# A change to a kernel

A Trainium2 kernel in raw Bass. Each change is traced through the code before it is run; then its result is given, and at the end why.

## The inputs

From the reference program:

~~~python
D_MODEL = 1024
BATCH = 1
SEQ = 256
DEPTH = 2
N_META = 16
BLOCK = 128
PAD = BLOCK - N_META
MLA_HEADS = 8
MLA_NOPE = 64
MLA_ROPE = 32
MLA_QK = MLA_NOPE + MLA_ROPE
MLA_V = 64
Q_LORA = 384
KV_LORA = 256
ROPE_BASE = 10000.0
FOX_HEADS = 8
FOX_DIM = 64
CONV_WIDTH = 3
D_FF = 4 * D_MODEL
EPS = 1e-6
NEG = -1e30
N_EVEN = (DEPTH + 1) // 2
N_ODD = DEPTH // 2
ATTN_SPLITS = (Q_LORA, KV_LORA, MLA_ROPE, FOX_HEADS * FOX_DIM, FOX_HEADS * FOX_DIM, FOX_HEADS * FOX_DIM, FOX_HEADS)
ATTN_IN = Q_LORA + KV_LORA + MLA_ROPE + 3 * FOX_HEADS * FOX_DIM + FOX_HEADS
MIX_OUT = MLA_HEADS * MLA_V + FOX_HEADS * FOX_DIM
N_MIXERS = 2
N_ATTN_LAYERS = (DEPTH + 1) // 2
N_MLSTM_LAYERS = DEPTH // 2
DA_HEADS = 8
DA_HEAD_DIM = 64
DA_V_DIM = 2 * DA_HEAD_DIM
DA_PROJ = 3 * DA_HEADS * 2 * DA_HEAD_DIM
Q_BLOCK = 128
REL_BUCKETS = 32
REL_MAX_DIST = 128
ML_HEADS = 4
ML_V_DIM = D_MODEL // ML_HEADS
ML_QK_DIM = ML_V_DIM // 2
ML_CHUNK = 64
CONV_WIDTH_2 = 4
D_FF_2 = 4 * D_MODEL
def setup_inputs(seed=0):
    out = dict(first_inputs(seed))
    for name, value in second_inputs(seed + 1).items():
        if name != "x":
            out[name + "_2"] = value
    return out
def setup_inputs(seed=0):
    import zlib
    import numpy as np
    out = dict(_drawn_inputs(seed))
    spreads = {}
    factors = {'g_mix': 3.331,
     'g_mlp': 3.057,
     'g_cq': 8.0,
     'g_ckv': 8.0,
     'g_q_mla': 8.0,
     'g_k_mla': 8.0,
     'g_q_fox': 8.0,
     'g_k_fox': 8.0,
     'b_forget': 64.0,
     'attn_lambda_q1_2': 200.0,
     'attn_lambda_k1_2': 3.395,
     'attn_lambda_q2_2': 23.208,
     'mlstm_norm_2': 13.216,
     'mlstm_b_i_2': 200.0,
     'mlstm_conv_b_2': 200.0,
     'mlstm_head_norm_2': 128.321,
     'rel_bias_2': 4.664,
     'attn_norm_2': 8.0,
     'attn_lambda_k2_2': 8.0,
     'attn_subln_2': 8.0,
     'mlp_norm_2': 8.0,
     'mlstm_conv_w_2': 4.613}
    for name, (base, spread) in spreads.items():
        noise = np.random.default_rng([zlib.crc32(name.encode()), seed]).standard_normal(out[name].shape)
        drawn = base * np.exp(spread * noise) if base else spread * noise
        out[name] = __import__('jax').numpy.asarray(drawn.astype(out[name].dtype))
    for name, factor in factors.items():
        out[name] = (out[name] * factor).astype(out[name].dtype)
    return out
~~~

## The kernel

This version passes the check below. Parts that the changes do not touch are left out, as marked.

~~~python
from contextlib import ExitStack
import concourse.bass as bass
from concourse import mybir
F32 = mybir.dt.float32
F32R = mybir.dt.float32r
ALU = mybir.AluOpType
ACT = mybir.ActivationFunctionType
P = 128
D = 1024
KB = D // P
N_META, SEQ = 16, 256
T = N_META + SEQ
HALO = N_META - 2
# ... lines 14 to 22 left out
NOPE, ROPE, QK, DV = 64, 32, 96, 64
Q_LORA, KV_LORA = 384, 256
CQB, CKVB = Q_LORA // P, KV_LORA // P
FOX = 64
COL_KPE = Q_LORA + KV_LORA
COL_FQ = COL_KPE + ROPE
COL_FLOG = COL_FQ + 3 * HEADS * FOX
S = SEQ
# ... lines 31 to 105 left out
VEC_A = [("g_mix", 16, P), ("g_mlp", 16, P), ("g_cq", CQB, P), ("g_ckv", CKVB, P), ("conv_w", 24, P),
         ("g_q_mla", 1, QK), ("g_k_mla", 1, QK), ("g_q_fox", 1, FOX), ("g_k_fox", 1, FOX), ("b_forget", 1, HEADS)]
# ... lines 108 to 116 left out
def build(nc, d, out):
# ... lines 118 to 133 left out
    FULL, HALOED, LAST = (0, T), (HALO, T - HALO), (N_META, S)
# ... lines 135 to 140 left out
    with ExitStack() as ctx:
# ... lines 142 to 179 left out
        with ExitStack() as s:
            aq, ak = sb("aq", [P, HEADS, T], F32, s), sb("ak", [P, HEADS, T], F32, s)
            az = sb("az", [P, N_Z, NT * TQ], F32, s)
# ... lines 183 to 188 left out
            bd, gqs = sb("bd", [P, P], F32, s), sb("gqs", [P, 16], F32, s)
# ... lines 190 to 219 left out
        names = """w_hi w_lo w_used psum_read const_in x_in lam_in_s x_right warm w_half w_first w_first_lo rel_in rel_mm rel_read rel_out mask_in rel_spread bias_in m_rt_mm m_rtok m_vread row_out row_in rows_in
            relu_done dn_scaled out_half cs_ready const_set pool_set h_ready x_hi x_ready sq_ready acc_ready norm_mm norm_ln norm_read rstd_ready
# ... lines 222 to 228 left out
        Z = {n: sem(n) for n in names}
# ... lines 230 to 291 left out
        def va(name, k=0, lo=0, hi=P):
            return vec_a[lo:hi, row_a[name] + k:row_a[name] + k + 1]
        def vb(name, k=0, lo=0, hi=P):
            return vec_b[lo:hi, row_b[name] + k:row_b[name] + k + 1]
# ... lines 296 to 372 left out
        def _(sp):
# ... lines 374 to 399 left out
            half = HEADS * FOX // 2
            fq, fk, fv = (COL_FQ + n * HEADS * FOX for n in range(3))
# ... lines 402 to 438 left out
        def _(act):
            A = nc.scalar.activation
            def split_hi(b, i=0, per=8):
                if b >= n_blocks:
                    return
                g = blocks[b][1]
                act.wait_ge(raw_ready[g % RAW], i * (16 * (per // 2 // RAW)) + 16 * (g // RAW + 1))
                if b >= RING:
                    act.wait_ge(w_used, i * per + (b - RING + 1))
                A(part_view(whi, b), raw_view(b), ACT.Copy).then_inc(w_hi, 1)
# ... lines 449 to 462 left out
            def norm(n, tok):
                rms(n, rstd, D, tok[1], Z["rstd_ready"], n + 1)
# ... lines 465 to 481 left out
            def out_proj(stage, n, tok):
                for j in range(KB):
                    if j < KB - 1:
                        split_hi(B[stage] + j + RING)
                    residual(n, j, tok, (psum_read, O[stage] + j + 1))
                split_hi(B[stage] + KB - 1 + RING)
            def mlp(m, tok):
                up, dn, c0 = f"up{m}", f"dn{m}", FB * m
                def up_blocks(i):
                    for j in range(8):
                        if m:
                            split_hi(B[up] + j + RING + (8 * i if isinstance(i, int) else 0), 0 if isinstance(i, int) else i, 8)
# ... lines 494 to 497 left out
                        else:
# ... lines 499 to 502 left out
                            split_hi(B[up] + j + RING + (8 * i if isinstance(i, int) else 0), 0 if isinstance(i, int) else i, 8)
# ... lines 504 to 508 left out
                norm(2 * m + 1, tok)
                if m == 3:
                    for j in range(FB):
                        split_hi(B[dn] + j + RING)
# ... lines 513 to 516 left out
                with act.Fori(0, 2) as i:
                    for j in range(16):
                        if j < 15:
                            split_hi(B[dn] + j + RING, i, 16)
                        if j % 8 >= 6:
                            o = 2 * (j // 8) + j % 8 - 6
                            residual(2 * m + 2, o, tok, (Z["h_ready"], 8 * m + o + 1), i)
                    split_hi(B[dn] + 15 + RING, i, 16)
            def out_square(c, a):
                act.wait_ge(Z["out_y"], TS * c + a + 1)
                if 2 * c + a:
                    act.wait_ge(Z["out_sq"], TS * c + a)
                A(o_sq[:, :], o_tok[:, a, o_cols(c)], ACT.Square, accum_out=o_sums[:, a, c:c + 1]).then_inc(Z["out_sq"], 1)
            nc.scalar.preload_act_table_set("natural_log_exp_and_others")
            act.dma_start(vecs[:, 0:P + na + nb], d["vecs"]).then_inc(Z["const_in"], 16)
            act.dma_start(rel_in[:, :], d["rel_in"]).then_inc(Z["rel_in"], 16)
            def x_high(k):
                act.wait_ge(Z["x_in" if k < KB // 2 else "x_right"], 16)
                A(at(xh, k, FULL), at(h, k, FULL), ACT.Copy, scale=gain(0, k)).then_inc(Z["x_hi"], 1)
            def x_square(k):
                act.wait_ge(Z["acc_ready"], max(k, 1))
                A(sq[:, k % 2, 0:T], at(h, k, FULL), ACT.Square).then_inc(Z["sq_ready"], 1)
            def first_hi(b, half):
                act.wait_ge(raw_ready[0] if half else Z["w_half"], 16)
                A(half_view(part_view(whi, b), half), half_view(raw_view(b), half), ACT.Copy).then_inc(w_hi if half else Z["w_first"], 1)
            act.wait_ge(Z["const_in"], 16)
            for half, ks in enumerate((range(6), range(6, KB))):
                for k in ks:
                    x_high(k)
                for b in range(2):
                    first_hi(b, half)
            for k in range(KB):
# ... lines 549 to 556 stand in the diff
            act.dma_start(rel_dram, rel_rows).then_inc(Z["rel_out"], 16)
            act.wait_ge(Z["rel_mm"], 1)
# ... lines 559 to 565 stand in the diff
                    act.wait_ge(Z["hss"], u - 3)
                A(asq[:, u % 4, :], a_z(z_in(FOX_J[u]))[:, 0:T], ACT.Square).then_inc(Z["hsq_ready"], 1)
            def mla_square(v):
                rows = QK if v % 4 < 2 else NOPE
                if v % 2:
                    act.wait_ge(w_used, B["a_uq0"] + v // 2 + 1)
                else:
                    act.wait_ge(Z["a_half"], v // 2 + 1)
                A(asq[0:rows, v % 4, :], PS[0:rows, a_bank(O["a_uk"] + v), 0:T], ACT.Square).then_inc(Z["hsq_ready"], 1)
            def head_rstd(u):
                fox = u < HEADS
                act.wait_ge(Z["hss"], u + 1)
                if u >= 4:
                    act.wait_ge(Z["hnorm"], u - 3)
                A(ars[:, u % 4, :], PS[:, MISC, 0:T], ACT.Ln, bias=eps[:, 0:1] if fox else 0.0,
                  scale=1.0 / FOX if fox else 1.0 / QK).then_inc(Z["hln"], 1)
                act.wait_ge(Z["hln"], u + 1)
                A(ars[:, u % 4, :], ars[:, u % 4, :], ACT.Exp, scale=-0.5).then_inc(Z["hrs"], 1)
            def a_values(e):
                act.wait_ge(Z["vt_t"], e + 1)
                A(vtok[:, :, e * P:(e + 1) * P], PS[0:TQ, SIDE, 0:NT * P].rearrange("p (i c) -> p i c", i=NT), ACT.Copy)\
                    .then_inc(Z["vt_ev"], 1)
            def a_exp(n):
                hd, i, t0, rows, w = a_tile(n)
                act.wait_ge(Z["a_max"], n + 1)
                if n >= 3:
                    act.wait_ge(Z["a_t"], n - 2)
                A(a_e[0:rows, n % 3, 0:w], a_sm[0:rows, n % 2, 0:w], ACT.Exp, bias=a_st[0:rows, 1, n:n + 1], scale=-1.0,
                  accum_out=a_st[0:rows, 2, n:n + 1]).then_inc(Z["a_exp"], 1)
            for j in range(A_LEAD):
                if 6 <= j:
                    head_rstd(j - 6)
                if j == A_LEAD - 1:
                    act.wait_ge(Z["pool_set"], 10)
                    a_exp(0)
                if j >= 4:
                    split_hi(B["a_in"] + j + RING)
                if j in FOX_J:
                    fox_square(FOX_J.index(j))
                if j in (8, 10):
                    a_values((j - 8) // 2)
                if j == 5:
                    act.wait_ge(Z["fg_abs"], 1)
                    A(fgate[:, 2, :], fgate[:, 1, :], ACT.Exp, scale=-1.0).then_inc(Z["fg_ln"], 1)
                    act.wait_ge(Z["fg_ln"], 1)
# ... lines 611 to 617 stand in the diff
                v = n - 14
                if 0 <= v < N_MLA:
                    mla_square(v)
                if 0 < n + 1 < N_A:
                    a_exp(n + 1)
                if n >= 8 and (n - 8) % (2 * NT) == 0:
                    p = (n - 8) // (2 * NT)
                    act.wait_ge(Z["a_ot"], p + 1)
                    A(at(yh, (p + 4) % 8, FULL), PS[:, SIDE, 0:T], ACT.Copy).then_inc(Z["y_hi"], 1)
                if n == 14:
                    act.wait_ge(Z["c_sum"], 3)
                    A(asq[QK:QK + 1, 0:2, :], PS[QK:QK + 1, MISC, 0:T].unsqueeze(1).broadcast_to((1, 2, T)), ACT.Identity,
                      bias=eps[QK:QK + 1, 2:3], scale=EPS * QK / Q_LORA).then_inc(Z["c_row"], 1)
                if n - 1 in V_PE:
                    a_values(V_PE[n - 1])
                if n == -1:
                    head_rstd(7)
                for half in range(2):
                    if n - 1 - half in USED:
                        split_hi_half(USED[n - 1 - half] + RING, half)
                j = 12 + n // 2
                if 2 <= n <= 12 and n % 2 == 0:
                    act.wait_ge(psum_read, j + 1)
                    if j in LATENT:
                        c = LATENT[j]
                        g = va("g_cq", c) if c < CQB else va("g_ckv", c - CQB)
                        A(at(ch, c, FULL), a_z(z_in(j))[:, 0:T], ACT.Copy, scale=g).then_inc(Z["c_hi"], 1)
                        act.wait_ge(Z["rel_out"], 16)
                        A(LATENT_SQ[c], a_z(z_in(j))[:, 0:T], ACT.Square).then_inc(Z["c_sq"], 1)
                    else:
                        A(kpe[NOPE:QK, 2, :], kpe[NOPE:QK, 0, :], ACT.Square).then_inc(Z["c_sq"], 1)
# ... lines 649 to 655 left out
            for q in range(KB):
                if q in (2, 5):
                    split_hi(B["a_om"] + q // 4 + RING)
                residual(1, q, HALOED, (psum_read, O["a_om"] + q + 1), squared=q < 4)
            split_hi(B["a_om"] + 2 + RING)
            for q in range(4, 6):
                square(1, q, HALOED)
            split_hi(B["a_om"] + 3 + RING)
# ... lines 664 to 668 left out
            norm(2, HALOED)
            for j in range(3 * KB):
                f = j % KB
                split_hi(B["c_in"] + j + RING)
                if KB <= j < 2 * KB:
                    act.wait_ge(psum_read, O["c_in"] + j + 1)
                    A(cy[:, f, :], gg[:, f, 0:S], ACT.Copy, scale=va("conv_w", f)).then_inc(Z["cc_w0"], 1)
# ... lines 676 to 684 left out
            norm(4, LAST)
# ... lines 686 to 723 left out
            for s in range(D_STEPS):
# ... lines 725 to 732 left out
                if s < D_STEPS - 1 and s != 4:
                    split_hi(B["d_in"] + s + RING)
# ... lines 735 to 744 left out
                if s == 4:
                    split_hi(B["d_in"] + s + RING)
# ... lines 747 to 762 left out
            split_hi(B["d_in"] + D_STEPS - 1 + RING)
            out_proj("d_out", 5, LAST)
            mlp(2, LAST)
            norm(6, LAST)
# ... lines 767 to 834 left out
            for j in range(M_LAST):
# ... lines 836 to 858 left out
                split_hi(B["m_in"] + j + RING)
# ... lines 860 to 875 left out
            split_hi(B["m_in"] + 22 + RING)
# ... lines 877 to 882 left out
            split_hi(B["m_in"] + 23 + RING)
# ... lines 884 to 889 left out
            split_hi(B["m_in"] + 24 + RING)
# ... lines 891 to 909 left out
        def _(dve):
            V = nc.vector
            steps = [0]
            def step(ins):
                steps[0] += 1
                ins.then_inc(Z["dve_step"], 1)
                dve.wait_ge(Z["dve_step"], steps[0])
# ... lines 917 to 920 left out
            def refine(idx, r, width, count):
# ... lines 922 to 924 left out
                step(mul(t, t, r))
                step(V.tensor_scalar(t, t, -0.5 / width, 1.5, ALU.mult, ALU.add))
                step(mul(r, r, t))
            def norm(n, tok, squared=False):
                dve.wait_ge(Z["rstd_ready"], n + 1)
                refine(n, rstd, D, tok[1])
                if squared:
                    step(mul(rstd2[:, 0:tok[1]], rstd[:, 0:tok[1]], rstd[:, 0:tok[1]]))
            def split_lo(b, i=0, per=8):
                if b >= n_blocks:
                    return
                dve.wait_ge(w_hi, i * per + (b + 1))
                V.tensor_tensor(part_view(wlo, b), raw_view(b), f32(part_view(whi, b)), ALU.subtract).then_inc(w_lo, 1)
            def split_lo_half(b, half):
                dve.wait_ge(w_hi, b + 1)
                ins = V.tensor_tensor(half_view(part_view(wlo, b), half), half_view(raw_view(b), half),
# ... lines 941 to 950 left out
            def out_proj(stage, n, tok):
# ... lines 952 to 960 left out
                for j in range(KB - 1):
                    add(j)
                    if j < KB - 2:
                        split_lo(B[stage] + j + RING)
# ... lines 965 to 968 left out
                for b in (KB - 2, KB - 1):
                    split_lo(B[stage] + b + RING)
            def mlp(m, tok):
                up, dn, c0 = f"up{m}", f"dn{m}", FB * m
                def up_blocks(i):
# ... lines 974 to 978 left out
                    for j in range(8):
# ... lines 980 to 986 left out
                        split_lo(B[up] + j + RING + (8 * i if isinstance(i, int) else 0), 0 if isinstance(i, int) else i, 8)
# ... lines 988 to 993 left out
                norm(2 * m + 1, tok, True)
                if m == 3:
                    for j in range(FB):
                        split_lo(B[dn] + j + RING)
# ... lines 998 to 1016 left out
                with dve.Fori(0, 2) as i:
                    for j in range(16):
# ... lines 1019 to 1032 left out
                        if j % 8 < 6:
                            split_lo(B[dn] + j + RING, i, 16)
                        else:
                            low_part(2 * m + 2, o, tok, i)
                        if j % 8 == 7:
                            split_lo(B[dn] + j - 1 + RING, i, 16)
                            split_lo(B[dn] + j + RING, i, 16)
# ... lines 1040 to 1044 left out
                                src[:, :, c:c + 32]).then_inc(Z["out_tr"], 1)
            def out_tile(c, a):
                if c == 0:
                    dve.wait_ge(w_used, B["dn3"] + 16)
                else:
                    dve.wait_ge(Z["out_sum"], a + 1)
                stt(o_tok[:, a, o_cols(c)], PS[:, o_bank(c, a), :], o_st[:, 0, a:a + 1], h_tok[:, a, o_cols(c)], ALU.mult, ALU.add)\
                    .then_inc(Z["out_y"], 1)
            def out_gained(c, a):
                dve.wait_ge(Z["out_y"], TS * c + a + 1)
                mul(o_out[:, a, o_cols(c)], o_tok[:, a, o_cols(c)], o_gain[:, o_cols(c)]).then_inc(Z["out_g"], 1)
            V.memset(eps[:, 0:1], EPS).then_inc(Z["const_set"], 1)
            V.memset(eps[:, 1:2], 1e-37).then_inc(Z["const_set"], 1)
            V.memset(eps[:, 2:3], EPS * EPS * QK).then_inc(Z["const_set"], 1)
            V.memset(ones[:, :], 1.0).then_inc(Z["const_set"], 1)
            dve.wait_ge(Z["const_set"], 4)
            V.tensor_copy(wlo[RING - 1][:, 0:2 * P].rearrange("p (a c) -> p a c", a=2), ones[:, :].unsqueeze(1).broadcast_to((P, 2, P)))\
                .then_inc(Z["const_set"], 1)
            for n in range(2):
                V.memset(tmp[:, n, :], 0.0).then_inc(Z["hid_ready"], 1)
            def first_lo(b, half):
                dve.wait_ge(w_hi if half else Z["w_first"], b + 1)
                V.tensor_tensor(half_view(part_view(wlo, b), half), half_view(raw_view(b), half),
                                f32(half_view(part_view(whi, b), half)), ALU.subtract).then_inc(w_lo if half else Z["w_first_lo"], 1)
            for half, ks in enumerate((range(6), range(6, KB))):
                for k in ks:
                    low_part(0, k, FULL)
                for b in range(2):
                    first_lo(b, half)
            split_lo(2)
            dve.wait_ge(Z["warm"], 1)
# ... lines 1076 to 1082 stand in the diff
                V.tensor_tensor_reduce(out=lam_tmp[:, n, :], in0=lam_in[:, 2 * n, :], in1=lam_in[:, 2 * n + 1, :], scale=1.0,
# ... lines 1084 to 1093 stand in the diff
                dve.wait_ge(Z["hrs"], u + 1)
                for e in range(2):
                    half = slice(FOX * e, FOX * e + FOX)
                    ins = stt((aq, ak)[k][0:FOX, 2 * a + e, :], z[half, 0:T], gqs[half, 2 * k:2 * k + 1], ars[half, u % 4, :],
                              ALU.mult, ALU.mult)
                ins.then_inc(Z["hnorm"], 1)
            def mla_norm(v):
                hd, r, z = 2 * (v // 4) + v % 2, ars[:, v % 4, :], a_z(z_mla(v))
                dve.wait_ge(Z["hrs"], HEADS + v + 1)
                dve.wait_ge(psum_read, O["a_uk"] + v + 1)
                if v % 4 < 2:
                    mul(aq[:, hd, :], z[:, 0:T], r).then_inc(Z["hnorm"], 1)
                else:
                    mul(ak[NOPE:P, hd, :], kpe[NOPE:P, 0, :], r[NOPE:P, :])
                    mul(ak[0:NOPE, hd, :], z[0:NOPE, 0:T], r[0:NOPE, :]).then_inc(Z["hnorm"], 1)
            def mla_read(v):
                dve.wait_ge(Z["hsq_ready"], HEADS + v + 1)
                if v in (1, 2):
                    dve.wait_ge(Z["vt_t"], v + 2)
                if v == 0 or v >= 8:
                    dve.wait_ge(Z["hnorm"], max(v + 1, HEADS))
                if v == 3:
                    dve.wait_ge(Z["c_sq"], 6)
                    dve.wait_ge(Z["c_lo"], 5)
                if v >= 10:
                    dve.wait_ge(Z["vt_t"], 5 if v < 14 else 6)
                mul(a_z(z_mla(v))[:, 0:T], PS[:, a_bank(O["a_uk"] + v), 0:T], (gq if v % 4 < 2 else gkv)[:, :]).then_inc(psum_read, 1)
            def latent_low(j):
                c = LATENT[j]
                g = va("g_cq", c) if c < CQB else va("g_ckv", c - CQB)
                dve.wait_ge(Z["c_hi"], sorted(LATENT).index(j) + 1)
                stt(at(cl, c, FULL), a_z(z_in(j))[:, 0:T], g, f32(at(ch, c, FULL)), ALU.mult, ALU.subtract).then_inc(Z["c_lo"], 1)
            def a_read(j):
                bk = a_bank(j)
                dve.wait_ge(w_used, B["a_in"] + j + 1)
                if j in (13, 15):
                    dve.wait_ge(Z["vt_t"], (j - 11) // 2)
                elif j >= 9 and j != 14:
                    dve.wait_ge(Z["hnorm"], j - 8 if j < A_LEAD else j - 11)
                if j == 4:
                    mul(fgate[:, 0, :], PS[0:HEADS, bk, 0:T], rstd[0:HEADS, :]).then_inc(psum_read, 1)
                elif j == 14:
                    mul(kpe[NOPE:QK, 0, :], PS[0:ROPE, bk, 0:T], rstd[0:ROPE, :]).then_inc(psum_read, 1)
                else:
                    mul(a_z(z_in(j))[:, 0:T], PS[:, bk, 0:T], rstd[:, :]).then_inc(psum_read, 1)
            def a_max(n):
                hd, i, t0, rows, w = a_tile(n)
                dve.wait_ge(Z["a_s"], n + 1)
                if n >= 2:
                    dve.wait_ge(Z["a_exp"], n - 1)
                V.tensor_tensor_reduce(out=a_sm[0:rows, n % 2, 0:w], in0=PS[0:rows, 2 + n % 2, 0:w],
                                       in1=amask[0:rows, (NT - 1) * TQ - t0:(NT - 1) * TQ - t0 + w], scale=-1.0, scalar=-3 * NEG,
                                       op0=ALU.add, op1=ALU.min, accum_out=a_st[0:rows, 1, n:n + 1]).then_inc(Z["a_max"], 1)
            for j in range(A_LEAD):
                if j == A_LEAD - 1:
# ... lines 1149 to 1154 stand in the diff
                    dve.wait_ge(psum_read, O["a_in"] + 5)
                    step(V.tensor_scalar(fgate[:, 0, :], fgate[:, 0, :], va("b_forget", 0, 0, HEADS), None, ALU.add))
                    stt(fgate[:, 1, :], fgate[:, 0, :], -1.0, fgate[:, 0, :], ALU.mult, ALU.max).then_inc(Z["fg_abs"], 1)
                if j == 6:
                    dve.wait_ge(Z["fg_ln"], 2)
                    step(stt(fgate[:, 1, :], fgate[:, 0, :], 0.0, fgate[:, 2, :], ALU.min, ALU.subtract))
                    step(V.memset(fgate[:, 0, :], 0.0))
                    V.tensor_tensor_scan(fgate[:, 3, :], fgate[:, 1, :], fgate[:, 0, :], 0.0, ALU.add, ALU.add).then_inc(Z["fg_rows"], 1)
                    dve.wait_ge(Z["fg_rows"], 1)
                    V.tensor_scalar(fgate[:, 2, :], fgate[:, 3, :], -1.0, None, ALU.mult).then_inc(Z["fg_rows"], 1)
                if 7 <= j < A_LEAD - 1:
                    fox_norm(j - 7)
                if j == 10:
                    dve.wait_ge(Z["mask_in"], 48)
                    dve.wait_ge(Z["pool_set"], 10)
                    V.tensor_scalar(gq[:, :], rope[:, :], gqs[:, 1:2], None, ALU.mult)
                    V.tensor_scalar(gkv[0:NOPE, :], rope[0:NOPE, :], va("g_k_mla", 0, 0, NOPE), None, ALU.mult).then_inc(Z["gq_set"], 1)
            def a_turn(n):
                hd, i, t0, rows, w = a_tile(n)
                dve.wait_ge(Z["a_t"], n + 1)
                if n >= 2:
                    dve.wait_ge(Z["a_o"], n - 1)
                src = PS[0:TQ, T_BANK, 0:(i + 1) * TQ].rearrange("p (k t) -> p k t", t=TQ)[:, :, 0:rows]
                dst = a_pT[:, n % 2, 0:(i + 1) * TQ].rearrange("p (k t) -> p k t", t=TQ)[:, :, 0:rows]
                V.tensor_copy(dst, src).then_inc(Z["a_pt"], 1)
            def a_scale(hd):
                p = hd // 2
                dve.wait_ge(Z["a_o"], NT * (hd + 1))
                if p >= 2:
                    dve.wait_ge(Z["a_ot"], p - 1)
                part = slice(NT * hd, NT * hd + NT)
                step(V.reciprocal(a_st[:, 3, part], a_st[:, 2, part]))
# ... lines 1187 to 1197 left out
            k0, k1 = kpe[NOPE:QK, 0, :], kpe[NOPE:QK, 1, :]
            sums = PS[:, MISC, 0:T]
            s_kv, r_kv, t = rstd2[NOPE:P, :], lnv[NOPE:P, :], gkv[NOPE:P, :]
            for n in range(-1, N_A + 3):
# ... lines 1202 to 1215 left out
                if n == 0:
                    split_lo(B["a_in"] + A_LEAD - 1 + RING)
                if 0 <= v < N_MLA:
                    mla_read(v)
                if n == 11:
                    dve.wait_ge(Z["c_ln"], 2)
                    step(mul(s_kv, s_kv, r_kv))
                    step(mul(t, s_kv, r_kv))
                if n == 13:
                    step(mul(t, t, r_kv))
                if n in (1, 2, 3):
                    fox_norm(4 + n)
                if n == 5:
                    step(V.tensor_scalar(k1, k0, va("g_k_mla", 0, NOPE, QK), None, ALU.mult))
                if n == 6:
                    step(V.stream_shuffle(kpe[QK:P, 1, :], k1, swap))
                    dve.wait_ge(Z["c_sum"], 1)
                    V.tensor_scalar(kpe[NOPE:NOPE + 1, 2, :], sums[NOPE:NOPE + 1, :], QK * EPS, None, ALU.add).then_inc(Z["c_row"], 1)
                if n == 7:
                    step(mul(k0, kpe[QK:P, 1, :], rope[QK:P, :]))
                if n == 8:
                    step(mul(k1, k1, rope[NOPE:QK, :]))
                if n == 9:
                    step(V.tensor_tensor(k1, k1, k0, ALU.add))
                if n == 10:
                    dve.wait_ge(Z["c_sum"], 2)
                    step(V.tensor_scalar(rstd2[:, :], sums, 1.0 / KV_LORA, EPS, ALU.mult, ALU.add))
# ... lines 1243 to 1245 left out
                if n == 13:
                    mul(k0, k1, rstd2[NOPE:QK, :])
                    step(mul(kpe[QK:P, 0, :], k1, rstd2[NOPE:QK, :]))
# ... lines 1249 to 1252 left out
                if n == 12:
                    step(V.tensor_scalar(t, t, -0.5, 1.5, ALU.mult, ALU.add))
# ... lines 1255 to 1257 left out
                if n >= 8 and (n - 8) % (2 * NT) == 0:
# ... lines 1259 to 1261 left out
                    V.tensor_tensor(at(yl, bl, FULL), PS[:, SIDE, 0:T], f32(at(yh, bl, FULL)), ALU.subtract).then_inc(Z["y_ready"], 1)
# ... lines 1263 to 1272 left out
            split_lo(B["a_om"] + RING)
# ... lines 1274 to 1279 left out
            split_lo(B["a_om"] + 1 + RING)
# ... lines 1281 to 1283 left out
            for b in (2, 3):
                split_lo(B["a_om"] + b + RING)
            mlp(0, HALOED)
            wide = HALOED[1]
            norm(2, HALOED, True)
            for j in range(3 * KB):
                f, bk = j % KB, bank("c_in", j)
                dve.wait_ge(w_used, B["c_in"] + j + 1)
                if j < KB:
                    mul(cg[:, f, :], PS[:, bk, 0:wide], rstd2[:, 0:wide]).then_inc(psum_read, 1)
                    split_lo(B["c_in"] + j + RING)
                elif j < 2 * KB:
# ... lines 1296 to 1298 left out
                    split_lo(B["c_in"] + j + RING)
                    dve.wait_ge(Z["cc_w0"], f + 1)
                    step(stt(cy[:, f, :], gg[:, f, 1:1 + S], va("conv_w", KB + f), cy[:, f, :], ALU.mult, ALU.add))
                    stt(cy[:, f, :], gg[:, f, 2:2 + S], va("conv_w", 2 * KB + f), cy[:, f, :], ALU.mult, ALU.add).then_inc(Z["cc_acc"], 1)
                else:
# ... lines 1304 to 1309 left out
                    if f < KB - 1:
                        split_lo(B["c_in"] + j + RING)
                    dve.wait_ge(Z["y_hi"], 8 + f + 1)
                    V.tensor_tensor(at(yl, f, LAST), cs[:, f % 2, :], f32(at(yh, f, LAST)), ALU.subtract).then_inc(Z["y_ready"], 1)
                    if f == KB - 1:
                        split_lo(B["c_in"] + j + RING)
            out_proj("c_out", 3, LAST)
            dve.wait_ge(Z["lam_exp"], 1)
            step(V.tensor_tensor(lam[:, 4:5], lam[:, 3:4], lam[:, 2:3], ALU.subtract))
            step(V.tensor_scalar(lam[:, 5:6], lam[:, 4:5], LAMBDA_INIT, None, ALU.subtract))
            step(stt(lam[:, 8:9], lam[:, 5:6], -1.0, lam[:, 5:6], ALU.mult, ALU.max))
            step(V.tensor_scalar(lam[:, 8:9], lam[:, 8:9], 1.0, None, ALU.max))
            step(V.reciprocal(lam[:, 9:10], lam[:, 8:9]))
            step(mul(lam[:, 10:11], lam[:, 5:6], lam[:, 9:10]))
            step(mul(lam[:, 11:12], lam[:, 9:10], lam[:, 9:10]))
            V.tensor_scalar(lam[:, 7:8], lam[:, 11:12], EPS, 1e-37, ALU.mult, ALU.max).then_inc(Z["lam_done"], 1)
            step(V.tensor_scalar(lam[:, 6:7], vb("attn_subln_2"), 1.0 - LAMBDA_INIT, None, ALU.mult))
            mlp(1, LAST)
            norm(4, LAST)
            dve.wait_ge(w_used, B["d_in"])
            def d_max(n):
# ... lines 1331 to 1335 left out
                for m in range(2):
                    ins = V.tensor_tensor_reduce(out=d_map(d_sm, n, m), in0=PS[:, d_score_bank(n), m * w:m * w + w],
                                                 in1=dbias[:, n // TS, S - w:S], scale=-float(DV) ** -0.5, scalar=-3 * NEG,
                                                 op0=ALU.add, op1=ALU.min, accum_out=d_st[:, 1, 2 * n + m:2 * n + m + 1])
                ins.then_inc(Z["d_max"], 1)
            def d_ratio(n):
                pair = slice(2 * n, 2 * n + 2)
                dve.wait_ge(Z["d_exp"], 2 * n + 2)
                step(V.reciprocal(d_st[:, 3, pair], d_st[:, 2, pair]))
# ... lines 1345 to 1377 left out
            for s in range(D_STEPS):
# ... lines 1379 to 1399 left out
                if s < D_STEPS - 1 and s != 4:
                    split_lo(B["d_in"] + s + RING)
# ... lines 1402 to 1405 left out
                if s == 4:
                    split_lo(B["d_in"] + s + RING)
# ... lines 1408 to 1416 left out
            split_lo(B["d_in"] + D_STEPS - 1 + RING)
            out_proj("d_out", 5, LAST)
            mlp(2, LAST)
            norm(6, LAST)
# ... lines 1421 to 1430 left out
            def m_products(hd):
# ... lines 1432 to 1434 left out
                for j in range(TS):
                    dve.wait_ge(Z["m_s"], TS * (hd + 1))
                    dve.wait_ge(Z["m_w"], TS * hd + j + 1)
                    stt(m_p[:, r, j, j * P:S], PS[:, 6, j * S + j * P:(j + 1) * S], float(ML_QK) ** -0.5, m_e[:, r, j, j * P:S],
# ... lines 1439 to 1483 left out
            def m_gate_rows():
                step(V.tensor_scalar(mgate[:, 3, :], mgate[:, 1, :], vb("mlstm_b_f_2", 0, 0, ML_HEADS), 0.0, ALU.add, ALU.min))
                dve.wait_ge(Z["mg_ln"], 3)
                step(V.tensor_tensor(mgate[:, 3, :], mgate[:, 3, :], mgate[:, 2, :], ALU.subtract))
                dve.wait_ge(Z["mg_zero"], 1)
                step(V.tensor_tensor_scan(mgate[:, 4, :], mgate[:, 3, :], mgate[:, 8, :], 0.0, ALU.add, ALU.add))
                step(stt(mgate[:, 5, :], mgate[:, 0, :], vb("mlstm_b_i_2", 0, 0, ML_HEADS), mgate[:, 4, :], ALU.add, ALU.subtract))
                step(V.tensor_tensor_scan(mgate[:, 6, :], mgate[:, 5, :], mgate[:, 5, :], 0.0, ALU.max, ALU.max))
                step(V.tensor_tensor(mgate[:, 7, :], mgate[:, 4, :], mgate[:, 6, :], ALU.add))
                V.tensor_scalar(mgate[:, 7, :], mgate[:, 7, :], -1.0, EXP_MAX, ALU.mult, ALU.min)
                V.tensor_scalar(mgate[:, 9, :], mgate[:, 6, :], -1.0, None, ALU.mult).then_inc(Z["mg_rows"], 1)
            def conv_rest(u):
# ... lines 1496 to 1500 left out
                for back in (1, 2, 3):
                    ins = stt(acc_f[:, back:], z_f[:, 0:S - back], vb("mlstm_conv_w_2", (3 - back) * KB + f), acc_f[:, back:],
                              ALU.mult, ALU.add)
                    if back < 3:
                        step(ins)
                    else:
                        ins.then_inc(Z["mq_conv"], 1)
            for j in range(M_LAST):
# ... lines 1509 to 1533 left out
                split_lo(B["m_in"] + j + RING)
# ... lines 1535 to 1545 left out
            split_lo(B["m_in"] + 22 + RING)
# ... lines 1547 to 1551 left out
            split_lo(B["m_in"] + 23 + RING)
# ... lines 1553 to 1559 left out
            split_lo(B["m_in"] + 24 + RING)
# ... lines 1561 to 1578 left out
        def _(pool):
            Gp = nc.gpsimd
            def sums(n, count, loop=False):
                if n >= 1:
                    pool.wait_ge(Z["norm_mm"], n - 1 + 1)
                Gp.memset(acc[:, 0:count], 0.0).then_inc(Z["acc_ready"], 1)
                def add(k, i=0):
                    if n in (3, 5, 7) and k < KB - 1:
                        pool.wait_ge(w_used, B[("c_out", "d_out", "m_out")[n // 2 - 1]] + k + 2)
                        pool.wait_ge(Z["x_ready"], 8 * n + k + 1)
                    elif n in (2, 4, 6) and k < 3:
                        pool.wait_ge(w_used, i * 16 + (B[f"dn{n // 2 - 1}"] + (8, 15, 16)[k]))
                    pool.wait_ge(Z["sq_ready"], i * 4 + (8 * n + k + 1))
                    pool.wait_ge(Z["acc_ready"], i * 4 + (9 * n + k + 1))
                    Gp.tensor_tensor(acc[:, 0:count], acc[:, 0:count], sq[:, k % 2, 0:count], ALU.add).then_inc(Z["acc_ready"], 1)
                if loop:
                    with pool.Fori(0, 2) as i:
                        for k in range(4):
                            add(k, i)
                else:
                    for k in range(KB):
                        add(k)
            def squares(m, count):
                up = f"up{m}"
                with pool.Fori(0, FB // 8) as i:
                    for j in range(8):
                        if m:
                            pool.wait_ge(Z["relu_done"], i * 8 + (FB * (m - 1) + j + 1))
                        else:
                            pool.wait_ge(psum_read, i * 8 + (O[up] + j + 1))
                        pool.wait_ge(Z["hid_ready"], i * 8 + (FB * m + j + 1))
                        Gp.tensor_tensor(act_s[:, j % 2, 0:count], act_r[:, j % 2, 0:count], act_r[:, j % 2, 0:count], ALU.mult)\
                            .then_inc(Z["hid_sq"], 1)
            for n in range(2):
                Gp.memset(act_s[:, n, :], 0.0).then_inc(Z["hid_sq"], 1)
# ... lines 1614 to 1628 stand in the diff
            Gp.memset(az[:, :, T:NT * TQ], 0.0).then_inc(Z["pool_set"], 1)
            pool.wait_ge(Z["pool_set"], 7)
            Gp.memset(a_pT[:, :, :], 0.0).then_inc(Z["pool_set"], 1)
            pool.wait_ge(Z["pool_set"], 8)
            Gp.memset(a_st[:, :, :], 1.0).then_inc(Z["pool_set"], 1)
            pool.wait_ge(Z["pool_set"], 9)
            Gp.memset(rope[0:NOPE, :], 1.0).then_inc(Z["pool_set"], 1)
            pool.wait_ge(Z["pool_set"], 10)
            sums(1, HALOED[1])
            squares(0, HALOED[1])
            sums(2, HALOED[1], True)
            for f in range(KB):
                pool.wait_ge(Z["cc_acc"], f + 1)
                Gp.tensor_tensor(cy[:, f, :], cy[:, f, :], rstd[:, 2:2 + S], ALU.mult).then_inc(Z["cc_y"], 1)
            for m in (1, 2, 3):
                sums(2 * m + 1, S)
                squares(m, S)
                if m < 3:
                    sums(2 * m + 2, S, True)
                if m == 1:
                    pool.wait_ge(w_used, B["d_in"])
                    for n, zeros in enumerate((dkh[0:DV, :, 1, :], dkh[DV:P, :, 0, :], dkl[0:DV, :, 1, :], dkl[DV:P, :, 0, :])):
                        if n:
                            pool.wait_ge(Z["d_zero"], n)
                        Gp.memset(f32(zeros), 0.0).then_inc(Z["d_zero"], 1)
                    pool.wait_ge(Z["d_zero"], 4)
                if m == 2:
                    def conv_pool(u):
                        j = QK_AT[QK_POOL[u]]
                        f = M_Z[j]
                        acc_f, z_f = zb(mqk, f), zb(mz, f)
                        pool.wait_ge(psum_read, m_reads(j))
                        Gp.tensor_scalar(acc_f, z_f, vb("mlstm_conv_w_2", 3 * KB + f), vb("mlstm_conv_b_2", f),
                                         ALU.mult, ALU.add).then_inc(Z["mq_odd_step"], 1)
                        for back in (1, 2, 3):
                            term = mt1[:, f * S:(f + 1) * S - back]
                            pool.wait_ge(Z["mq_odd_step"], 6 * u + 2 * back - 1)
                            Gp.tensor_scalar(term, z_f[:, 0:S - back], vb("mlstm_conv_w_2", (3 - back) * KB + f), None, ALU.mult)\
                                .then_inc(Z["mq_odd_step"], 1)
                            pool.wait_ge(Z["mq_odd_step"], 6 * u + 2 * back)
                            Gp.tensor_tensor(acc_f[:, back:], acc_f[:, back:], term, ALU.add)\
                                .then_inc(Z["mq_odd_step" if back < 3 else "mq_conv_odd"], 1)
                    def silu_pool(c):
                        f = M_Z[QK_AT[c]]
                        pool.wait_ge(Z["mq_exp"], c + 1)
                        Gp.tensor_tensor(zb(mqk, f), zb(mqk, f), zb(mt1, f), ALU.mult).then_inc(Z["mq_done"], 1)
                    Gp.memset(mgate[:, 8, :], 0.0).then_inc(Z["mg_zero"], 1)
                    Gp.memset(m_cut[:, :], 0.0).then_inc(Z["m_causal"], 1)
                    pool.wait_ge(Z["m_causal"], 1)
                    Gp.affine_select(out=m_cut[:, 0:P], in_=m_cut[:, 0:P], compare_op=ALU.is_ge, fill=NEG, base=0, pattern=[[1, P]],
# ... lines 1679 to 1689 left out
        def _(pe):
# ... lines 1691 to 1744 left out
            def norm(n, count, src=None):
                idx = n
                if n == 1:
                    pe.wait_ge(Z["hln"], HEADS + N_MLA)
                pe.wait_ge(Z["acc_ready"], 9 * n + 9)
                if idx >= 1:
                    pe.wait_ge(Z["norm_read"], idx)
                mm(PS[:, MISC, 0:count], ones[:, :], acc[:, 0:count], start=True, stop=True).then_inc(Z["norm_mm"], 1)
# ... lines 1753 to 1761 left out
            def mlp(m, tok):
# ... lines 1763 to 1768 left out
                norm(2 * m + 1, tok[1])
# ... lines 1770 to 1800 left out
            def a_block(j, ks):
                b = B["a_in"] + j
                if ks[0] == 0:
                    a_free(j)
                    pe.wait_ge(w_lo, b + 1)
                for k in ks:
                    last = product(b, k, std_cols, at(xh, k, FULL), at(xl, k, FULL), PS[:, a_bank(j), 0:T], k == 0, k == KB - 1)
                if ks[-1] == KB - 1:
                    last.then_inc(w_used, 1)
            def a_up(v):
                o, b = O["a_uk"] + v, B["a_uq0"] + v // 2
                kbs, first = (CQB, 0) if v % 4 < 2 else (CKVB, CQB)
                a_free(o)
                pe.wait_ge(w_lo, b + 1)
                pe.wait_ge(Z["c_lo"], 5)
                for k in range(kbs):
                    last = product(b, k, half_cols(v), at(ch, first + k, FULL), at(cl, first + k, FULL), PS[:, a_bank(o), 0:T],
                                   k == 0, k == kbs - 1)
                last.then_inc(w_used if v % 2 else Z["a_half"], 1)
            def a_part(stage, q, ks):
                o, b = O[stage] + q, B[stage] + q // 2
                if ks[0] == 0:
                    a_free(o)
                    pe.wait_ge(w_lo, b + 1)
                for k in ks:
                    pe.wait_ge(Z["y_ready"], k + 1 + (4 if stage == "a_om" else 0))
                    kk = k + (0 if stage == "a_om" else 4)
                    last = product(b, k, half_cols(q), at(yh, kk, HALOED), at(yl, kk, HALOED), PS[:, a_bank(o), 0:HALOED[1]],
                                   k == 0, k == 3)
                if ks[-1] == 3:
                    last.then_inc(w_used if q % 2 else Z["a_half"], 1)
            def head_sums(u):
# ... lines 1833 to 1839 stand in the diff
                    pe.wait_ge(Z["hln"], u)
                rows = P if u < HEADS else QK + 1 if u % 4 < 2 else NOPE + 1
                mm(PS[:, MISC, 0:T], (bd if u < HEADS else ones)[0:rows, :], asq[0:rows, u % 4, :], start=True, stop=True)\
                    .then_inc(Z["hss"], 1)
            def a_values(e):
                if 1 <= e <= 3 or e == 5:
                    pe.wait_ge(Z["vt_ev"], e)
                if e in (4, 6, 7):
                    pe.wait_ge(Z["y_ready"], (3, 0, 4, 5)[e - 4])
                if e < 4:
                    pe.wait_ge(psum_read, (6, 7, 12, 13)[e])
                    z = a_z(z_in((5, 6, 11, 12)[e]))
                    for i in range(NT):
                        last = nc.tensor.transpose(PS[0:TQ, SIDE, i * P:(i + 1) * P], z[:, i * TQ:(i + 1) * TQ], ident[:, :])
                else:
                    v = 4 * (e - 4) + 2
                    pe.wait_ge(psum_read, O["a_uk"] + v + 2)
                    for i in range(NT):
                        for odd in range(2):
                            c = i * P + odd * DV
                            last = nc.tensor.transpose(PS[0:TQ, SIDE, c:c + DV], a_z(z_mla(v + odd))[NOPE:P, i * TQ:(i + 1) * TQ],
                                                       ident[NOPE:P, NOPE:P])
                last.then_inc(Z["vt_t"], 1)
            def latent_sums(c):
                if c in (0, 3):
                    pe.wait_ge(Z["c_row"], 2 if c == 0 else 1)
                if c != 2:
                    pe.wait_ge(Z["c_sq"], (5, 6, 0, 4, 4)[c])
                last = mm(PS[:, MISC, 0:T], ones[:, :], LATENT_SQ[c], start=c in (0, 3), stop=c in (1, 4))
                if c in (1, 4):
                    last.then_inc(Z["c_sum"], 1)
            def a_scores(n):
                hd, i, t0, rows, w = a_tile(n)
                k = FOX + 2 if hd < HEADS else P
                if n < 2:
                    pe.wait_ge(psum_read, 10 + n)
                else:
                    pe.wait_ge(Z["a_max"], n - 1)
                if i == 0:
# ... lines 1879 to 1912 left out
            for some in (range(KB // 2), range(KB // 2, KB)):
                for j in range(2):
                    pe.wait_ge(w_lo if some[0] else Z["w_first_lo"], j + 1)
                    for k in some:
                        if j == 0:
                            pe.wait_ge(Z["x_ready"], k + 1)
                        last = product(B["a_in"] + j, k, std_cols, at(xh, k, FULL), at(xl, k, FULL), PS[:, a_bank(j), 0:T],
# ... lines 1920 to 1922 left out
            for j in range(2, A_LEAD):
# ... lines 1924 to 1930 left out
                if j == 3:
                    norm(0, T)
# ... lines 1933 to 1936 left out
            for n in range(N_A + 2):
# ... lines 1938 to 1947 left out
                if n == 5:
                    pe.wait_ge(Z["c_sq"], 2)
                    pe.wait_ge(Z["hln"], HEADS)
                    mm(PS[:, MISC, 0:T], ones[NOPE:QK, :], kpe[NOPE:QK, 2, :], start=True, stop=True).then_inc(Z["c_sum"], 1)
# ... lines 1952 to 1981 left out
            norm(2, HALOED[1])
# ... lines 1983 to 2073 left out
            norm(4, S)
# ... lines 2075 to 2171 left out
            norm(6, S)
# ... lines 2173 to 2231 left out
def kernel(**inputs):
# ... lines 2233 to 2236 left out
    turned = _np.r_[NOPE + ROPE // 2:QK, NOPE:NOPE + ROPE // 2]
    def rows(vecs):
        table = []
        for name, r, w in vecs:
            part = _np.zeros((r, P), _np.float32)
            part[:, 0:w] = _np.asarray(inputs[name]).reshape(r, w)
            if name == "g_q_mla":
                part[:, QK:P] = part[:, turned]
# ... lines 2245 to 2257 left out
    w_uq = _np.asarray(inputs["w_uq"]).reshape(1, Q_LORA, HEADS, QK)
# ... lines 2259 to 2269 left out
~~~

## The check

Each version is built for the chip and then run in the instruction-level simulator with its race detector on. The run must end, and the outputs must be finite and agree with the reference within bounds. A version can fail by a data race, a semaphore race, a deadlock, NaN or inf, wrong values, a read of memory that it has not written, or a refusal by the build. The simulator fills memory that was never written with NaN and refuses most reads of bytes that still belong to an earlier tile. The race detector takes semaphore waits and drains, with what follows from them, as order. Queue order serves between TensorE's matmuls and transposes, except in the row-tile case below; on another engine it does not order a compute instruction's write after an earlier compute instruction's read, whatever the distance. It also counts as data races, when nothing orders them, two engines on one PSUM bank and 32-partition quadrant, reads included; two matmuls from different row tiles of one tiling mode into one bank and quadrant; and two Pool instructions in which different Q7 cores both read or both write the same 16 partitions, the cores being counted from each operand's start partition. A wait on an engine's compute instruction covers its earlier compute instructions. Most reads of SBUF or PSUM bytes last written under another tensor's name are refused, padding included.

## Change 1, to the kernel above

~~~diff
--- before.py
+++ after.py
@@ -549,8 +549,10 @@
                 x_square(k)
                 if k in (1, 2):
                     split_hi(1 + k)
-            for b in range(4, 8):
+            for b in range(4, 7):
                 split_hi(b)
+            norm(0, FULL)
+            split_hi(7)
             act.wait_ge(Z["lam_dot"], 2)
             A(lam[:, 2:4], lam[:, 0:2], ACT.Exp).then_inc(Z["lam_exp"], 1)
             act.wait_ge(Z["rel_read"], 1)
@@ -559,7 +561,6 @@
             act.dma_start(amask[:, :], d["c_mask"]).then_inc(Z["mask_in"], 16)
             act.dma_start(rope[NOPE:QK, :], d["c_cos"]).then_inc(Z["mask_in"], 16)
             act.dma_start(rope[QK:P, :], d["c_sin"]).then_inc(Z["mask_in"], 16)
-            norm(0, FULL)
             def fox_square(u):
                 act.wait_ge(psum_read, FOX_J[u] + 1)
                 if u >= 4:
@@ -611,7 +612,7 @@
                     A(fgate[:, 2, :], fgate[:, 2, :], ACT.Ln, bias=1.0).then_inc(Z["fg_ln"], 1)
                 if j == 7:
                     act.wait_ge(Z["fg_rows"], 2)
-                    act.wait_ge(Z["pool_set"], 2)
+                    act.wait_ge(Z["pool_set"], 5)
                     act.dma_start(aq[FOX + 1:FOX + 2, :, :], fgate[:, 3, :]).then_inc(Z["fg_sent"], 16)
                     act.dma_start(ak[FOX:FOX + 1, :, :], fgate[:, 2, :]).then_inc(Z["fg_sent"], 16)
             for n in range(-1, N_A + 3):
@@ -1076,7 +1077,7 @@
             split_lo(3)
             dve.wait_ge(Z["rel_mm"], 1)
             V.tensor_scalar(rel_rows, PS[0:HEADS, 5, 0:3 * P], float(DV) ** 0.5, None, ALU.mult).then_inc(Z["rel_read"], 1)
-            for b in range(4, 8):
+            for b in range(4, 7):
                 split_lo(b)
             dve.wait_ge(Z["lam_in_s"], 64)
             for n in range(2):
@@ -1084,10 +1085,11 @@
                                        scalar=0.0, op0=ALU.mult, op1=ALU.add, accum_out=lam[:, n:n + 1]).then_inc(Z["lam_dot"], 1)
             dve.wait_ge(Z["lam_dot"], 2)
             norm(0, FULL)
-            for lo in (0, FOX):
-                V.tensor_scalar(gqs[lo:lo + FOX, 0:1], va("g_q_fox", 0, 0, FOX), float(FOX) ** -0.5, None, ALU.mult)
-                V.tensor_scalar(gqs[lo:lo + FOX, 2:3], va("g_k_fox", 0, 0, FOX), 1.0, None, ALU.mult)
-            step(V.tensor_scalar(gqs[:, 1:2], va("g_q_mla"), float(QK) ** -0.5, None, ALU.mult))
+            def head_gains():
+                for lo in (0, FOX):
+                    V.tensor_scalar(gqs[lo:lo + FOX, 0:1], va("g_q_fox", 0, 0, FOX), float(FOX) ** -0.5, None, ALU.mult)
+                    V.tensor_scalar(gqs[lo:lo + FOX, 2:3], va("g_k_fox", 0, 0, FOX), 1.0, None, ALU.mult)
+                step(V.tensor_scalar(gqs[:, 1:2], va("g_q_mla"), float(QK) ** -0.5, None, ALU.mult))
             def fox_norm(u):
                 a, k = 2 * (u // 4) + u % 2, u // 2 % 2
                 z = a_z(z_in(FOX_J[u]))
@@ -1149,6 +1151,9 @@
                     dve.wait_ge(Z["pool_set"], 10)
                     a_max(0)
                 a_read(j)
+                if j == 3:
+                    split_lo(7)
+                    head_gains()
                 if 4 <= j < A_LEAD - 1:
                     split_lo(B["a_in"] + j + RING)
                 if j == 4:
@@ -1614,15 +1619,15 @@
             sums(0, T)
             pool.wait_ge(Z["acc_ready"], 9)
             pool.wait_ge(Z["rel_mm"], 1)
+            Gp.memset(bd[:, :], 0.0).then_inc(Z["pool_set"], 1)
+            for e in range(2):
+                pool.wait_ge(Z["pool_set"], 1 + e)
+                Gp.memset(bd[FOX * e:FOX * e + FOX, FOX * e:FOX * e + FOX], 1.0).then_inc(Z["pool_set"], 1)
+            pool.wait_ge(Z["pool_set"], 3)
             pool.wait_ge(Z["lam_dot"], 2)
             Gp.memset(aq[FOX:FOX + 2, :, :], 1.0).then_inc(Z["pool_set"], 1)
-            pool.wait_ge(Z["pool_set"], 1)
+            pool.wait_ge(Z["pool_set"], 4)
             Gp.memset(ak[FOX:FOX + 2, :, :], 1.0).then_inc(Z["pool_set"], 1)
-            pool.wait_ge(Z["pool_set"], 2)
-            Gp.memset(bd[:, :], 0.0).then_inc(Z["pool_set"], 1)
-            for e in range(2):
-                pool.wait_ge(Z["pool_set"], 3 + e)
-                Gp.memset(bd[FOX * e:FOX * e + FOX, FOX * e:FOX * e + FOX], 1.0).then_inc(Z["pool_set"], 1)
             pool.wait_ge(Z["pool_set"], 5)
             Gp.memset(a_e[:, :, T:NT * TQ], 0.0).then_inc(Z["pool_set"], 1)
             pool.wait_ge(Z["pool_set"], 6)
@@ -1833,7 +1838,7 @@
                 pe.wait_ge(Z["hsq_ready"], u + 1)
                 if u == 0:
                     pe.wait_ge(Z["norm_read"], 1)
-                    pe.wait_ge(Z["pool_set"], 7)
+                    pe.wait_ge(Z["pool_set"], 3)
                 elif u == HEADS:
                     pe.wait_ge(Z["c_row"], 3)
                 else:
~~~

### Trace

1. The diff, hunk by hunk.
 - ACT start: the loop of `split_hi` ends at 6; `norm(0, FULL)` now comes before `split_hi(7)`, the `lam` Exp and the rel DMA. It touches rstd, PSUM bank MISC, w_hi and rstd_ready.
 - ACT: the old `norm(0, FULL)` after the mask DMAs is removed.
 - ACT at j == 7: the wait on pool_set goes from 2 to 5, before the DMAs into aq and ak.
 - DVE start: `split_lo` stops at 6.
 - DVE: the gqs writes become `head_gains()`.
 - DVE at j == 3: `split_lo(7)` and `head_gains()` follow `a_read(3)`.
 - Pool: the three bd memsets move before the lam_dot wait and the aq/ak memsets; pool_set is renumbered.
 - PE `head_sums(0)`: the wait on pool_set goes from 7 to 3.

2. ACT order and deadlock. Block 4 at start and `B["a_in"] + j + RING` at j = 4 give 8 after block 7, so RING is 4. `split_hi(6)` waits w_used 3, and `split_hi(7)` waits w_used 4. Can `norm(0, FULL)` on ACT wait for something behind it? The result it reads is PE's MISC matmul (`if j == 3: norm(0, T)`), which waits `acc_ready` 9. Pool's `sums(0, T)` needs sq_ready 1 to 8, all from `x_square`, earlier on ACT. PE's blocks 2 and 3 need w_lo 3 and 4, fed by `split_hi(2)` and `split_hi(3)` in the x_square loop. Nothing printed needs block 7 by then. No cycle appears.

3. DVE order. First, `split_lo(4)` to `split_lo(6)` wait w_hi 5 to 7, all before ACT's norm. Then lam_dot, and `norm(0, FULL)` waits rstd_ready 1. Then a_read(0) to a_read(3) wait w_used 1 to 4. `split_lo(7)` waits w_hi 8, from `split_hi(7)`, which needs w_used 4: already met. At j = 4 comes `split_lo(8)`, so w_lo still rises in block order. PE blocks 4, 5, 6 need w_lo 5 to 7, available before a_read(0); block 7 needs w_lo 8, after a_read(3), whose own input is block 3. The chain moves forward.

4. The waits that the old ACT norm had in front. It followed lam_dot 2, rel_read 1 and rel_mm 1. Does the earlier norm need them? It writes the norm's own buffers from MISC, while the rel result is read from bank 5. The printed code shows no shared bytes between rstd and rel_rows; the allocations are left out, so no claim is made beyond that.

5. gqs. The readers are `fox_norm` (from j = 7, `gqs[half, 2 * k:2 * k + 1]`) and the gq product at j == 10. `head_gains()` runs at j == 3 and its last instruction is a `step`, whose wait on dve_step covers the earlier DVE writes. The step counter follows emission order. Closed.

6. The Pool numbers, by hand. bd zero gives 1; e = 0 waits 1, gives 2; e = 1 waits 2, gives 3. After the wait for 3, lam_dot 2, aq gives 4; wait 4, ak gives 5; wait 5, a_e tail gives 6; wait 6, az tail gives 7; then a_pT 8, a_st 9, rope 10. The total is unchanged, so every wait for 10 still means all of them. ACT's new wait for 5 covers both aq and ak before the DMAs into `aq[FOX + 1:...]` and `ak[FOX:...]`. That one is correct.

7. bd and its earlier position. The bd memsets now follow acc_ready 9 and rel_mm 1 but not lam_dot. `bd` is a named tensor of its own, and its printed reader is the `head_sums` matmul for u < HEADS. Its wait for 3 covers all three bd writes. As far as bd alone goes, 3 is exact.

8. What else did the old wait for 7 order on PE? Value 7 is reached by
 `Gp.memset(az[:, :, T:NT * TQ], 0.0).then_inc(Z["pool_set"], 1)`.
 That is the padding of every az row, columns 272 up to NT*TQ. Is the padding read by PE? `a_values(e)` for e < 4 does
 `nc.tensor.transpose(PS[0:TQ, SIDE, i * P:(i + 1) * P], z[:, i * TQ:(i + 1) * TQ], ident[:, :])`
 with `z = a_z(z_in(...))`, and i running to NT-1. The last trip ends at NT*TQ, so it takes in the padding. The other printed accesses of az (`a_read`, `mla_read`, fox_square, latent_low) use `0:T` only. The memset is therefore what supplies those columns.

9. Does another wait put `a_values(0)` behind value 7? Its own wait is `psum_read` 6, which is DVE's a_read(5). For e = 0 there is no vt_ev wait and no y_ready wait. DVE's waits on pool_set are for 10, at j == 10 and at j == A_LEAD-1, both after a_read(5). ACT waits 5 at j == 7, which covers ak but not a_e or az, and 10 only at A_LEAD-1.

10. Could `a_values(0)` sit so late on PE that DVE's j == 10 wait orders it anyway? ACT calls its `a_values(0)` at j == 8 and waits vt_t 1, after `split_hi(12)`. `split_hi(13)` comes at ACT's j == 9, behind that wait. PE's transpose for e = 0 must thus be issued before block 13, or ACT would stall for ever. Block 12 asks for w_lo 13, DVE's j = 8 split, still before DVE's wait for 10. A psum_read of 11 is raised by a_read(10), which also precedes that wait. Only psum_read 12 or later would carry the order, and `a_free(12)` would have to ask for nearly its own number to give that. Likewise hnorm 4 comes from fox_norm(3), before the j == 10 wait. The PE loop lines around 1924 to 1936 are left out; a separate wait there is not shown.

11. Is there a path by time alone? Pool does the aq and ak memsets, then the a_e and az tails, soon after lam_dot, and these probably finish before the first transpose, some blocks later. That would leave the values right, with zeros in the padding. But the check counts only semaphore waits and drains as order, and the Trainium skill says engines run unsynchronized and meet only through semaphores. Pool's write of az columns from 272 on and PE's read of them have no printed wait between them.

12. The later readers. `a_exp(0)` waits 10, so the a_e tail, a_pT and a_st are covered; DVE's a_max follows its own wait for 10. PE's reads of a_e go through a_exp. So az is the one uncovered item among values 4 to 7, with `a_values(0)` the first read.

13. Weighing. The order of norm, the block 7 splits, gqs, ACT's 5 and bd all close. The weakened PE wait leaves the az padding memset unordered against the SIDE transposes, and this holds on every schedule by the printed waits. An uninitialized read would need Pool to be actually late, which is less likely. The forecast is a data race on az between Pool and TensorE; the remaining doubt is a wait in the unprinted PE lines.

Verdict before the run: it fails with a data race (chance of passing: 8 in 100).

### Result

The version failed with a data race.

~~~text
RaceCondition: Single-core race (core 0)
READ(az) without proper synchronization with prior op WRITE(az) which is Pool instruction #23, but this READ is only synchronized with Pool instructions through #19.
Prior Instruction I-7598 :  PL Memset wait:S[pool_set]>=6 out=[dt.float32@az_set+272:[[2304, 128], [288, 8], [1, 16]]] mode=Const constant=0  update:S[pool_set]++1
Current Instruction I-8522 :  PE Matmult out=[dt.float32@PS_set+3840:[[4096, 96], [1, 128]]] in=[dt.float32@vecs_set:[[288, 128], [1, 128]], dt.float32@az_set+1344:[[2304, 128], [1, 96]]] start_tensor_calc=True stop_tensor_calc=True is_transpose=True tile_size=(128, 128) tile_position=(0, 0)  update:S[vt_t]++1
~~~

## Trying a fix

Steps 8 to 10 found it. The READ is TensorE's first SIDE transpose over `az` padding; the WRITE is Pool memset #23, waiting `pool_set` 6 and raising it to 7. Pool #19 is the last `bd` memset, value 3. `a_values(0)` needs 7; `head_sums(0)` may keep 3.

~~~diff
--- before.py
+++ after.py
@@ -1848,4 +1848,6 @@
                     .then_inc(Z["hss"], 1)
             def a_values(e):
+                if e == 0:
+                    pe.wait_ge(Z["pool_set"], 7)
                 if 1 <= e <= 3 or e == 5:
                     pe.wait_ge(Z["vt_ev"], e)
~~~

The wait puts the `az` tail memset before the first transpose, and PE order carries it to every later one. Pool reaches 7 from `acc_ready` 9, `rel_mm` 1 and `lam_dot` 2, none of which needs that transpose, so no cycle arises. Increment 8 follows Pool's own wait for 7. The remaining risk is another read that relied on the old 7, or an overlay of `bd` in the left-out allocations. Chance of passing: 87 in 100.

The patched version passed the check.

The pass bears out that `a_values(0)` lacked this order; it was simulated, not run on a chip. It cures the fault and keeps every line of change 1, giving up overlap of the first value transposes, and of the TensorE work behind them, with Pool's memsets. Restoring 7 in `head_sums(0)` would also serve, but undo its 3. The message's `az_set+1344` is 4 · 288 + 192, so the reported read is a third trip, columns 192 to 287, the only trip of its loop that reaches the padding.

## Why change 1 failed

The deciding rule is that engines are ordered only by semaphore waits and drains, with what follows from them; it comes from the check, and the Trainium skill's architecture page says that engines synchronize only through semaphores. Before the change, `head_sums(0)` waited for 7 although bd alone needed 5. The rest of that wait protected the later transposes. The hazard is real; whether Pool would be late on a chip, and whether stale padding would reach an output, is not run and unclear.

The trace in hindsight. Step 8 decided it by asking what else the old wait for 7 ordered; steps 9 and 10 showed that no printed wait on the way carries value 7. Step 8 falls short in one place: its list of other printed accesses of az that "use `0:T` only" leaves out the `e >= 4` branch, where `a_z(z_mla(v + odd))[NOPE:P, i * TQ:(i + 1) * TQ]` also reads columns 272 to 287. The finding does not depend on it, and in the patched version the wait at `e == 0` covers those later reads by PE order. Step 10 left open a wait in unprinted PE lines; the message settles that none covered the az memset. That the reported pair is `a_values(0)` is likely, as the message does not name e; the pass supports it.

To carry over. When a wait on a shared count is lowered to just what its own instruction needs, list every access that the old value ordered and the new one does not, and find for each the later reads and writes, padding columns included, on that engine or on engines that take their order from it, that relied on the old value.
